# Transformer block with latent attention, window pooling, product-key experts and gated embedding

A Trainium2 kernel in raw Bass, and a series of changes to it. Each change is traced through the code, then its result is given.

The kernel streams numbered weight units through five engine programs that are ordered only by counted semaphores. For each unit `sp` loads two halves into `raw`, `act` writes the rounded copy `w_hi`, and `dve` (or `pool`, for three units) writes the remainder `w_lo`; `pe` then runs three matmul passes per block from one of two weight slots. Input units 0 to 12 are followed by head 0, two value units, four pooling matmuls, the third value unit and the remaining heads. Later phases run the output projection, the product-key search, 32 expert groups and the gated projection. Results leave the eight PSUM banks through `act` and `dve`, and counts such as `in_out`, `v_out`, `y_ready` and `e_scaled` tell `pe` when a bank may be overwritten.

## The inputs

The reference program's inputs, by name, type and shape:

~~~text
x: float32 [1, 512, 2048]
p: float32 [1, 1, 512, 256]
positions: int32 [1, 512]
mix_norm_g: float32 [1, 2048]
w_in: float32 [1, 2048, 1600]
pool_w: float32 [1, 4, 128, 128]
pool_scale: float32 [1, 512]
q_norm_g: float32 [1, 512]
w_uq: float32 [1, 512, 2304]
kv_norm_g: float32 [1, 512]
w_ukv: float32 [1, 512, 3072]
w_o: float32 [1, 2048, 2048]
ffn_norm_g: float32 [1, 2048]
peer_wq: float32 [1, 2048, 2048]
peer_sub_keys: float32 [1, 8, 2, 128, 128]
peer_u: float32 [1, 16384, 2048]
peer_v: float32 [1, 16384, 2048]
ple_norm_g: float32 [1, 2048]
ple_w_gate: float32 [1, 2048, 2048]
ple_w_proj: float32 [1, 256, 2048]
final_norm_g: float32 [2048]
~~~

## The kernel

This version passes the check below. Parts that the changes do not touch are left out, as marked.

~~~python
from contextlib import ExitStack
import concourse.bass as bass
import numpy as np
from concourse import mybir
F32 = mybir.dt.float32
F32R = mybir.dt.float32r
BF16 = mybir.dt.bfloat16
U32 = mybir.dt.uint32
I32 = mybir.dt.int32
ALU = mybir.AluOpType
ACT = mybir.ActivationFunctionType
AX = mybir.AxisListType
P = 128
T = 512
D = 2048
DC = D // P
TC = T // P
EPS = 1e-6
HEADS = 12
LC = 512 // P
QK = 192
SCALE = QK ** -0.5
WINDOWS = (2, 4, 8, 16)
PH = 8
TOPK = 16
NK = 128
HK = PH * TOPK
D_PLE = 256
U_IN = 0
N_IN = 13
U_HEAD0 = U_IN + N_IN
HEAD_HALF = 6
U_V = U_HEAD0 + 1
N_V = HEADS // 4
U_HEAD = U_V + N_V - 1
U_WO = U_HEAD + HEADS
U_WQ = U_WO + DC
GROUP = 4
N_GROUPS = NK // GROUP
U_ALONE = U_WQ + 2 * PH + 2 * (PH - 1)
ALONE = 3
U_BLOCK = U_ALONE + ALONE
U_PEER = U_WQ + 2 * PH + N_GROUPS
PER_GROUP = 7
N_PEER = PER_GROUP * N_GROUPS
U_PROJ = U_PEER + N_PEER
U_GATE = U_PROJ + 2
N_UNITS = U_GATE + DC
C_IDENT, C_IOTA, C_MASK, C_DUP = 0, 128, 256, 384
C_GAIN = 512
G_MIX, G_FFN, G_PLE, G_FIN, G_Q, G_KV, G_POOL = (C_GAIN + o for o in (0, 16, 32, 48, 64, 68, 72))
N_GAIN = 76
TB = 32
N_TB = T // TB
OH = 8
def build_block(nc, x_t, p_t, positions, gains, consts, rope_cols, pool_inv, w_in, pool_w, w_head, w_v,
                w_o, w_q, keys, u_t, v, w_proj, w_gate, out_t):
    ctx = ExitStack()
    with ctx:
        base = (nc.sbuf_base + 63) // 64 * 64
        h_dram = nc.dram_tensor("spilled_scores", (N_GROUPS, P, T), F32, kind="Internal").ap()
        g_dram = nc.dram_tensor("gate_matrix", (N_TB, P, NK, TB), F32, kind="Internal").ap()
        def at(name, offset, shape, dtype=F32):
            return nc.alloc_sbuf_tensor_at(name, shape, dtype, offset=base + offset)
        K = 1024
# ... lines 66 to 151 left out
        bank = [ctx.enter_context(nc.psum_tensor(f"bank{i}", [P, T], F32)) for i in range(8)]
        def sem(name):
            return ctx.enter_context(nc.semaphore(name))
# ... lines 155 to 236 left out
        PER_TOPK = 20
        ROPE_STEPS = 11
        ACC = DC + 1
        def a_slot(m, par):
            return m if m or not par else GROUP
        def head_block(j):
            return j if j < HEAD_HALF else j - HEAD_HALF + 8
        def chunk(tensor, n):
            if isinstance(n, int):
                return tensor[:, n, :]
            return tensor[:, bass.ds(n, 1), :].rearrange("p a t -> p (a t)")
        def peer_unit(g, k):
            return g * PER_GROUP + U_PEER + 1 + k
        def peer_slot(k, par):
            return (U_PEER + 1 + k + par) % 2
        ORDER = (1, 3, 2)
        def spilled(n):
            return n * GROUP + GROUP - 1
        block = ctx.enter_context(nc.Block())
        @block.sync
        def _(sp):
            def load_unit(u, halves, parts=(0, 1)):
                for s in parts:
                    if not isinstance(u, int) or u > 0:
                        sp.wait_ge(lo_ready, 2 * u - 1 + s)
                    dst, src = halves(s)
                    sp.dma_start(dst, src).then_inc(raw_loaded[s], 16)
            def packed(w, n):
                return lambda s: (raw[s][:, :, :], w[n, :, 8 * s:8 * s + 8, :])
            def v_part(g, quarter):
                vr = v.rearrange("(g m e) (q c) -> g q e m c", g=N_GROUPS, m=GROUP, q=4)
                return lambda s: (raw[s][:, :, :].rearrange("p (m c) e -> p m (c e)", m=2),
                                  vr[g, quarter, :, 2 * s:2 * s + 2, :])
            sp.dma_start(gain[:, :], gains).then_inc(small_in, 16)
            for i in range(4):
                if i < 2:
                    load_unit(0, packed(w_in, 0), parts=(i,))
                sp.dma_start(h[:, 4 * i:4 * i + 4, :], x_t[:, 4 * i:4 * i + 4, :]).then_inc(x_in[i], 16)
            sp.dma_start(ident[:, :], consts[:, C_IDENT:C_IDENT + P]).then_inc(const_in, 16)
            sp.dma_start(iota[:, :], consts[:, C_IOTA:C_IOTA + P]).then_inc(const_in, 16)
            sp.dma_start(mask_f[:, :], consts[:, C_MASK:C_MASK + P]).then_inc(const_in, 16)
            sp.dma_start(dup[:, :], consts[:, C_DUP:C_DUP + P]).then_inc(const_in, 16)
            sp.dma_start(rope_c[:, :], rope_cols).then_inc(const_in, 16)
# ... lines 280 to 298 left out
            sp.wait_ge(weights_used, U_WQ)
            sp.dma_start(k_all[:, :, :], keys).then_inc(keys_in, 16)
            load_unit(U_WQ + 1, packed(w_q, 1))
            with sp.Fori(1, PH) as i:
# ... lines 303 to 321 left out
            sp.wait_ge(spill_stored, 16 * N_GROUPS)
            def load_g(g, par):
                sp.dma_start(g_tile[par][:, :, :, :],
                             g_dram[:, :, bass.ds(g * GROUP, GROUP), :].rearrange("b j i t -> j b i t")
                             ).then_inc(g_in[par], 16)
                sp.dma_start(h_pre[par][:, :], h_dram[g]).then_inc(h_in[par], 16)
            def peer_group(g, par, first=False, last=False):
                if not first:
                    for m in range(1, GROUP - 1):
                        load_unit(peer_unit(g, m - 1), packed(u_t, g * GROUP + m))
                if first:
                    load_unit(peer_unit(g, 2), packed(u_t, (g + 1) * GROUP))
                    load_g(g + 1, 1 - par)
                elif not last:
                    sp.wait_ge(e_gated, GROUP * g)
                    load_g(g + 1, 1 - par)
                    load_unit(peer_unit(g, 2), packed(u_t, (g + 1) * GROUP))
                for q in range(4):
                    load_unit(peer_unit(g, 3 + q - (1 if last else 0)), v_part(g, q))
            load_g(0, 0)
            peer_group(0, 0, first=True)
            sp.dma_start(pt[:, :, :], p_t).then_inc(p_in, 16)
            peer_group(1, 1)
            with sp.Fori(1, N_GROUPS // 2 - 1) as g2:
                peer_group(2 * g2, 0)
                peer_group(2 * g2 + 1, 1)
            peer_group(N_GROUPS - 2, 0)
            peer_group(N_GROUPS - 1, 1, last=True)
            for n in range(2):
                load_unit(U_PROJ + n, packed(w_proj, n))
            with sp.Fori(0, DC) as n:
                load_unit(n + U_GATE, packed(w_gate, n))
            for i in range(DC // 2):
                sp.wait_ge(fin_ready, 2 * i + 2)
                sp.dma_start(out_t[:, 2 * i:2 * i + 2, :], proj[:, 2 * i:2 * i + 2, :]).then_inc(out_stored, 16)
            sp.wait_ge(out_stored, 16 * (DC // 2))
        @block.tensor
        def _(pe):
            def passes(out, blk, slot, m_hi, m_lo, first, last):
                pe.matmul(out, w_hi[slot][:, blk, :], m_hi, start=first, stop=False)
                pe.matmul(out, w_hi[slot][:, blk, :], m_lo, start=False, stop=False)
                return pe.matmul(out, w_lo[slot][:, blk, :], m_hi, start=False, stop=last)
            def half_in(u, s):
                pe.wait_ge(lo_ready, 2 * u + 1 + s)
            def unit(u, slot, out, x_hi, x_lo, before=None, quarter_done=None):
                for b in range(16):
                    if b % 8 == 0:
                        half_in(u, b // 8)
                    if before:
                        before(b)
                    mm = passes(out[:, :], b, slot, x_hi[:, b, :], x_lo[:, b, :], b == 0, b == 15)
                    if b == 15:
                        mm.then_inc(weights_used, 1)
                    if quarter_done and b % 4 == 3:
                        quarter_done(b // 4)
            def in_unit(u, slot):
                if not isinstance(u, int) or u >= 2:
                    pe.wait_ge(in_out, u - 1)
                unit(u, slot, bank[slot], x1_hi, x1_lo)
            unit(0, 0, bank[0], x1_hi, x1_lo, before=lambda b: pe.wait_ge(x1_ready, b + 1))
            def x_sum(quarter):
                if quarter == 1:
                    pe.wait_ge(pool_step, DC - 1)
                    pe.matmul(bank[7][:, :], ones[:, :], x_acc[:, :], start=True, stop=True).then_inc(stat_sum, 1)
            unit(1, 1, bank[1], x1_hi, x1_lo, quarter_done=x_sum)
            with pe.Fori(1, 3) as i:
                in_unit(2 * i, 0)
                in_unit(2 * i + 1, 1)
            def latent_sum(i):
                pe.wait_ge(lat_sq, i + 1)
                pe.wait_ge(stat_var, i + 1)
                for c in range(LC):
                    mm = pe.matmul(bank[7][:, :], ones[:, :], sq_l[:, c, :], start=(c == 0), stop=(c == LC - 1))
                mm.then_inc(stat_sum, 1)
            latent_sum(0)
            with pe.Fori(0, 2) as i:
# ... lines 398 to 400 left out
            pe.wait_ge(key_turned, 1)
            pe.matmul(bank[6][:, :], dup[:, :], key_p[:, :], start=True, stop=True).then_inc(key_sum, 1)
            in_unit(10, 0)
            in_unit(11, 1)
            in_unit(12, 0)
            def project(part, u, slot, out, lat):
                for c in range(LC):
                    blk = head_block(LC * part + c)
                    if blk % 8 == 0:
                        half_in(u, blk // 8)
                    mm = passes(out[:, :], blk, slot, l_hi[lat][:, c, :], l_lo[lat][:, c, :], c == 0, c == LC - 1)
                mm.then_inc((q_done, r_done, weights_used)[part], 1)
            def scores(hd):
                pe.wait_ge(act_proj, 2 * hd + 2)
                pe.wait_ge(dve_proj, hd + 1)
                for t in range(TC):
                    n = (t + 1) * P
                    ts = slice(t * P, n)
                    out = bank[2 + t]
                    pe.matmul(out[:, 0:n], q_n[:, ts], k_n[:, 0:n], start=True, stop=False)
                    pe.matmul(out[:, 0:n], q_r[:, ts], key_r[:, 0:n], start=False, stop=False)
                    pe.matmul(out[:, ts], ident_b[:, :], mask_b[:, :], start=False, stop=True)\
                      .then_inc(scores_done, 1)
# ... lines 424 to 456 left out
            pe.wait_ge(in_out, N_IN)
            project(0, U_HEAD0, U_HEAD0 % 2, bank[0], 0)
            project(1, U_HEAD0, U_HEAD0 % 2, bank[1], 0)
            pe.wait_ge(act_proj, 1)
            project(2, U_HEAD0, U_HEAD0 % 2, bank[0], 1)
            pe.wait_ge(key_ready, 1)
            def values(n):
                slot = (U_V + n) % 2
                for t in range(TC):
                    ts = slice(t * P, (t + 1) * P)
                    if n == N_V - 1 and t < 2:
                        pe.wait_ge(y_ready, 3 + t)
                    elif 4 * n + t >= 2:
                        pe.wait_ge(v_out, 4 * n + t - 1)
                    out = bank[6 + t % 2][:, :]
                    for c in range(LC):
                        if t == 0 and c % 2 == 0:
                            half_in(U_V + n, c // 2)
                        hi_c, lo_c = (w[slot][:, 4 * c:4 * c + 4, :].rearrange("p h d -> p (h d)") for w in (w_hi, w_lo))
                        pe.matmul(out, l_hi[1][:, c, ts], hi_c, start=(c == 0), stop=False)
                        pe.matmul(out, l_hi[1][:, c, ts], lo_c, start=False, stop=False)
                        mm = pe.matmul(out, l_lo[1][:, c, ts], hi_c, start=False, stop=(c == LC - 1))
                    mm.then_inc(v_made if t < TC - 1 else weights_used, 1)
            for n in range(N_V - 1):
                values(n)
            for g in range(4):
                pe.wait_ge(pooled, g + 1)
                if g < 2:
                    pe.wait_ge(v_out, 4 * (N_V - 1) - 1 + g)
                else:
                    pe.wait_ge(y_ready, g - 1)
                pe.matmul(bank[6 + g % 2][:, :], pool_wt[:, g, :], z[:, 9 + g, :], start=True, stop=True)\
                  .then_inc(pool_mixed, 1)
            values(N_V - 1)
            scores(0)
            with pe.Fori(0, (HEADS - 2) // 2) as i:
                for k in range(2):
                    head(2 * i + 1 + k, (U_HEAD + 1 + k) % 2, k)
            head(HEADS - 1, (U_HEAD + HEADS - 1) % 2, 0)
            def last_head(b):
# ... lines 497 to 499 left out
                if b == 13:
                    mix_head(HEADS - 1, 1)
                pe.wait_ge(y_ready, b + 1)
            pe.wait_ge(act_proj, 2 * HEADS)
            pe.wait_ge(dve_proj, HEADS)
# ... lines 505 to 518 left out
            pe.wait_ge(acc_step, ACC)
            pe.matmul(bank[7][:, :], ones[:, :], acc[:, :], start=True, stop=True).then_inc(stat_sum, 1)
            unit(U_WQ + 1, (U_WQ + 1) % 2, bank[1], x2_hi, x2_lo)
            pe.wait_ge(keys_in, 16)
# ... lines 523 to 573 left out
            unit(U_PEER, U_PEER % 2, bank[0], x2_hi, x2_lo, quarter_done=groups(N_TB - 1))
            def first_product(u, slot, b, scaled):
                if scaled is not None:
                    pe.wait_ge(e_scaled, scaled)
                unit(u, slot, bank[b], x2_hi, x2_lo)
            def second_product(g, par, q, u, slot, first=False):
                if q == 0:
                    pe.wait_ge(e_ready, GROUP * g + GROUP)
                half_in(u, 0)
                half_in(u, 1)
                for c in range(4):
                    if not (first and q == 0):
                        pe.wait_ge(v_added, 16 * g + 4 * q - 3 + c)
                    for m in range(GROUP):
                        a = a_slot(m, par)
                        mm = passes(bank[2 + c][:, :], 4 * m + c, slot, a_hi[a][:, :], a_lo[a][:, :],
                                    m == 0, m == GROUP - 1)
                    mm.then_inc(v_done if c < 3 else weights_used, 1)
            def peer_group(g, par, first=False, last=False):
                for k, scaled in enumerate((g * GROUP, g * GROUP + 1, g * GROUP + 2)[:2 if last else 3]):
                    first_product(peer_unit(g, k), peer_slot(k, par), (1 + k + par) % 2,
                                  None if first and k == 0 else scaled)
                for q in range(4):
                    k = 3 + q - (1 if last else 0)
                    second_product(g, par, q, peer_unit(g, k), peer_slot(k, par), first)
            peer_group(0, 0, first=True)
# ... lines 600 to 606 left out
            for n in range(DC):
# ... lines 608 to 610 left out
                if n >= 4:
                    pe.wait_ge(dve_proj_out if n % 2 else act_proj_out, n // 2 - 1)
                elif n >= 2:
                    pe.wait_ge(v_added, 16 * N_GROUPS - 5 + n)
                for c in range(2):
                    mm = passes(bank[n % 4][:, :], b + c, u % 2, pt_hi[:, c, :], pt_lo[:, c, :], c == 0, c == 1)
                mm.then_inc(weights_used if n % 8 == 7 else proj_done, 1)
            pe.wait_ge(x3_ready, DC)
            pe.wait_ge(act_proj_out, DC // 2)
            pe.wait_ge(dve_proj_out, DC // 2)
            unit(U_GATE, U_GATE % 2, bank[0], x2_hi, x2_lo)
            pe.wait_ge(acc_step, 2 * ACC)
            pe.matmul(bank[7][:, :], ones[:, :], acc[:, :], start=True, stop=True).then_inc(stat_sum, 1)
            unit(U_GATE + 1, (U_GATE + 1) % 2, bank[1], x2_hi, x2_lo)
            with pe.Fori(1, DC // 2) as i:
# ... lines 626 to 628 left out
            pe.wait_ge(acc_step, 3 * ACC)
            pe.matmul(bank[7][:, :], ones[:, :], acc[:, :], start=True, stop=True).then_inc(stat_sum, 1)
        @block.scalar
        def _(act):
            def hi(u, slot, halves=(0, 1), n=8):
                for s in halves:
                    act.wait_ge(raw_loaded[s], 16 * u + 16)
                    if s == 0 and not (isinstance(u, int) and u < 2):
                        act.wait_ge(weights_used, u - 1)
                    act.activation(w_hi[slot][:, 8 * s:8 * s + n, :], raw[s][:, 0:n, :], ACT.Copy)\
                       .then_inc(hi_ready, 1)
            def alone():
                act.wait_ge(small_in, 16)
            def std(k, buf):
                act.wait_ge(stat_var, k + 1)
                act.activation(buf[:, :], buf[:, :], ACT.Sqrt).then_inc(stat_std, 1)
            act.wait_ge(small_in, 16)
            for i in range(4):
                if i < 2:
                    hi(0, 0, halves=(i,))
                act.wait_ge(x_in[i], 16)
                for c in range(4 * i, 4 * i + 4):
                    act.activation(x1_hi[:, c, :], h[:, c, :], ACT.Copy, scale=gain[:, c:c + 1])\
                       .then_inc(x1_hi_ready, 1)
                if i == 3:
                    hi(1, 1)
                for c in range(4 * i, 4 * i + 4):
                    act.activation(sq_x[:, c, :], h[:, c, :], ACT.Square).then_inc(sq_ready, 1)
            act.wait_ge(rope_step, ROPE_STEPS)
            act.activation(table[:, :], ang[:, :], ACT.Sin).then_inc(rope_sin, 1)
            std(0, rinv)
            with act.Fori(0, 2) as i:
                hi(2 * i + 2, 0)
                hi(2 * i + 3, 1)
            def latent_sq(i):
                act.wait_ge(in_out, 4 * i + 4)
                act.activation(sq_l[:, :, :], z[:, 4 * i:4 * i + 4, :], ACT.Square).then_inc(lat_sq, 1)
            def latent_hi(i):
                for c in range(LC):
                    act.wait_ge(lat_norm, 4 * i + c + 1)
                    act.activation(l_hi[i][:, c, :], z[:, 4 * i + c, :], ACT.Copy).then_inc(lat_hi, 1)
            hi(6, 0)
            latent_sq(0)
# ... lines 672 to 681 left out
            act.wait_ge(key_sum, 1)
            act.activation(key_r[:, :], bank[6][:, :], ACT.Copy).then_inc(key_ready, 1)
            hi(U_HEAD0, U_HEAD0 % 2, n=HEAD_HALF)
            def head_q(hd):
                act.wait_ge(q_done, hd + 1)
                act.activation(q_n[:, :], bank[0][:, :], ACT.Copy, scale=SCALE).then_inc(act_proj, 1)
            def head_k(u):
                act.wait_ge(weights_used, u + 1)
                act.activation(k_n[:, :], bank[0][:, :], ACT.Copy).then_inc(act_proj, 1)
            def head_turned(hd, t):
                act.wait_ge(turned, 4 * hd + t + 1)
# ... lines 693 to 695 left out
            def head_mixed(hd, y):
                alone()
                act.wait_ge(mixed, hd + 1)
                act.activation(y, bank[6][:, :], ACT.Copy).then_inc(y_hi, 1)
            def head_exp(hd):
                for t in range(TC):
                    lo, n = t * (t + 1) // 2, t + 1
                    act.wait_ge(neg_ready, 4 * hd + t + 1)
                    act.activation(prob[:, lo:lo + n, :].rearrange("p c k -> p (c k)"), bank[2 + t][:, 0:n * P],
                                   ACT.Exp, bias=neg_max[:, t:t + 1], accum_out=row_sum[:, t:t + 1])\
                       .then_inc(exp_ready, 1)
            def head(hd, slot, n=HEAD_HALF):
                u = hd + U_HEAD
                hi(u + 1, 1 - slot, n=n)
                head_q(hd)
                head_turned(hd - 1, 1)
                head_k(u)
                head_turned(hd - 1, 3)
                head_exp(hd)
                head_mixed(hd - 1, chunk(x1_hi, hd + 3))
            hi(U_V, U_V % 2)
            head_q(0)
            head_k(U_HEAD0)
            for n in range(1, N_V):
                hi(U_V + n, (U_V + n) % 2)
            for g in range(4):
                act.wait_ge(pool_mixed, g + 1)
                act.activation(x1_hi[:, g, :], bank[6 + g % 2][:, :], ACT.Copy,
                               scale=gain[:, G_POOL - C_GAIN + g:G_POOL - C_GAIN + g + 1]).then_inc(pool_hi, 1)
            hi(U_HEAD + 1, (U_HEAD + 1) % 2, n=HEAD_HALF)
            head_exp(0)
            with act.Fori(0, (HEADS - 2) // 2) as i:
                for k in range(2):
                    head(2 * i + 1 + k, (U_HEAD + 1 + k) % 2)
            head(HEADS - 1, (U_HEAD + HEADS - 1) % 2, n=8)
            head_turned(HEADS - 1, 1)
# ... lines 732 to 831 left out
            def peer_group(g, par, first=False, last=False):
                p = g * GROUP + 1
                if first:
                    hi(peer_unit(g, 1), peer_slot(1, par))
                    gelu(0)
                    hi(peer_unit(g, 2), peer_slot(2, par))
                    gated_hi(0, a_slot(0, par))
                    activate(p, a_slot(1, par))
                else:
                    hi(peer_unit(g, 1), peer_slot(1, par))
                    activate(p, a_slot(1, par))
                    hi(peer_unit(g, 2), peer_slot(2, par))
                activate(p + 1, a_slot(3, par))
                activate(p + 2, a_slot(2, par))
                if not last:
                    hi(peer_unit(g, 3), peer_slot(3, par))
                    activate(p + 3, a_slot(0, 1 - par))
                for q in range(4):
                    k = 4 + q - (1 if last else 0)
                    hi(peer_unit(g, k), peer_slot(k, par))
                    if last:
                        for c in range(4 * q, 4 * q + 4):
                            third_hi(c)
            for s in range(2):
                act.wait_ge(g_stored[s], 16 * (N_TB // 2))
            peer_group(0, 0, first=True)
            act.wait_ge(p_in, 16)
            for c in range(2):
                act.activation(pt_hi[:, c, :], pt[:, c, :], ACT.Copy).then_inc(p_hi, 1)
            peer_group(1, 1)
            with act.Fori(1, N_GROUPS // 2 - 1) as g2:
# ... lines 863 to 865 left out
            peer_group(N_GROUPS - 1, 1, last=True)
            hi(U_PROJ + 1, (U_PROJ + 1) % 2)
            for n in range(0, DC, 2):
                if n == 8:
                    hi(U_GATE, U_GATE % 2)
                act.wait_ge(proj_done, n + 1 - n // 8)
                act.activation(proj[:, n, :], bank[n % 4][:, :], ACT.Copy).then_inc(act_proj_out, 1)
            hi(U_GATE + 1, (U_GATE + 1) % 2)
            std(4, rinv)
            def gate_out(n, k, more=True):
                if more:
                    hi(n + U_GATE + 1, (U_GATE + 1 + k) % 2)
                act.wait_ge(gate_pre, n + 1)
                act.activation(g_sig[:, :], g_pre[:, :], ACT.Sigmoid).then_inc(gate_sig, 1)
                alone()
                act.wait_ge(h_end, n + 1)
                act.activation(bank[2 + k][:, :], chunk(h, n), ACT.Square).then_inc(end_sq, 1)
# ... lines 883 to 892 left out
        def _(dve):
            def lo(u, slot, halves=(0, 1), n=8):
                for s in halves:
                    dve.wait_ge(hi_ready, 2 * u + s + 1)
                    dve.tensor_tensor(w_lo[slot][:, 8 * s:8 * s + n, :], raw[s][:, 0:n, :],
                                      w_hi[slot][:, 8 * s:8 * s + n, :].bitcast(F32), ALU.subtract)\
                       .then_inc(lo_ready, 1)
            def inverse(k, buf, n):
                dve.wait_ge(stat_sum, k + 1)
                dve.tensor_scalar(buf[:, :], bank[7][:, :], 1.0 / n, EPS, ALU.mult, ALU.add).then_inc(stat_var, 1)
                dve.wait_ge(stat_std, k + 1)
                dve.reciprocal(buf[:, :], buf[:, :]).then_inc(stat_inv, 1)
                dve.wait_ge(stat_inv, k + 1)
            dve.memset(ones[:, :], 1.0).then_inc(consts_done, 1)
            for c in range(DC):
                if c % 4 == 0 and c < 8:
                    lo(0, 0, halves=(c // 4,))
                dve.wait_ge(x1_hi_ready, c + 1)
                dve.scalar_tensor_tensor(x1_lo[:, c, :], h[:, c, :], gain[:, c:c + 1],
                                         x1_hi[:, c, :].bitcast(F32), ALU.mult, ALU.subtract).then_inc(x1_ready, 1)
            lo(1, 1)
            dve.wait_ge(const_in, 16 * 8)
            dve.tensor_copy(ident_b[:, :], ident[:, :]).then_inc(consts_done, 1)
            dve.tensor_copy(mask_b[:, :], mask_f[:, :]).then_inc(consts_done, 1)
            rope = [0]
            def rope_do(ins):
                rope[0] += 1
                ins.then_inc(rope_step, 1)
                dve.wait_ge(rope_step, rope[0])
            two_pi = 2 * np.pi
            c1 = 6.28125
# ... lines 924 to 931 left out
                rope_do(dve.scalar_tensor_tensor(ang[:, :], turn[:, :], -c, ang[:, :], ALU.mult, ALU.add))
            rope_do(dve.tensor_scalar(ang[:, :], ang[:, :], rope_c[:, 1:2], None, ALU.add))
            rope_do(dve.tensor_scalar(turn[:, :], ang[:, :], float(np.float32(np.pi)), -two_pi, ALU.is_gt, ALU.mult))
            rope_do(dve.tensor_tensor(ang[:, :], ang[:, :], turn[:, :], ALU.add))
            rope_do(dve.tensor_scalar(ang[:, :], ang[:, :], 3.1415925, -3.1415925, ALU.min, ALU.max))
            assert rope[0] == ROPE_STEPS
            inverse(0, rinv, D)
            def in_evict(u, slot):
                dve.wait_ge(weights_used, u + 1)
                dve.tensor_tensor(chunk(z, u), bank[slot][:, :], rinv[:, :], ALU.mult).then_inc(in_out, 1)
            def latent(i):
                inverse(i + 1, rinv_l, LC * P)
                for c in range(LC):
                    zc = z[:, 4 * i + c, :]
                    dve.scalar_tensor_tensor(zc, zc, gain[:, G_Q - C_GAIN + 4 * i + c:G_Q - C_GAIN + 4 * i + c + 1],
                                             rinv_l[:, :], ALU.mult, ALU.mult).then_inc(lat_norm, 1)
                for c in range(LC):
                    dve.wait_ge(lat_hi, 4 * i + c + 1)
                    dve.tensor_tensor(l_lo[i][:, c, :], z[:, 4 * i + c, :], l_hi[i][:, c, :].bitcast(F32),
                                      ALU.subtract).then_inc(lat_ready, 1)
            in_evict(0, 0)
            with dve.Fori(0, 2) as i:
# ... lines 954 to 966 left out
            dve.wait_ge(rope_sin, 1)
            dve.tensor_tensor(key_p[:, :], z[:, 8, :], table[:, :], ALU.mult).then_inc(key_turned, 1)
            lo(11, 1)
            latent(1)
# ... lines 971 to 975 left out
            def head_rv(hd):
                dve.wait_ge(r_done, hd + 1)
                dve.scalar_tensor_tensor(q_r[:, :], bank[1][:, :], SCALE, table[:, :], ALU.mult, ALU.mult)\
                   .then_inc(dve_proj, 1)
            def values_out(n):
                for t in range(TC):
                    if t < TC - 1:
                        dve.wait_ge(v_made, (TC - 1) * n + t + 1)
                    else:
                        dve.wait_ge(weights_used, U_V + n + 1)
                    dve.tensor_copy(v_all[:, 4 + 4 * n:8 + 4 * n, t * P:(t + 1) * P],
                                    bank[6 + t % 2][:, :].rearrange("p (h d) -> p h d", h=4)).then_inc(v_out, 1)
            def head_turned(hd, t):
                dve.wait_ge(turned, 4 * hd + t + 1)
                dve.tensor_copy(prob_t[:, 0:t + 1, t * P:(t + 1) * P],
                                bank[6][:, 0:(t + 1) * P].rearrange("p (c q) -> p c q", q=P)).then_inc(dve_turned, 1)
            def head_mixed(hd, n):
                dve.wait_ge(y_hi, hd + 1)
                dve.tensor_tensor(chunk(x1_lo, n), bank[6][:, :], chunk(x1_hi, n).bitcast(F32), ALU.subtract)\
                   .then_inc(y_ready, 1)
            def head_softmax(hd):
                for t in range(TC):
# ... lines 998 to 1003 left out
                for t in range(TC):
                    a = t * (t + 1) // 2
                    pt_ = prob[:, a:a + t + 1, :]
                    dve.tensor_scalar(pt_, pt_, row_inv[:, t:t + 1], None, ALU.mult).then_inc(prob_ready, 1)
            lo(U_V, U_V % 2)
            head_rv(0)
            for n in range(N_V - 1):
                lo(U_V + n + 1, (U_V + n + 1) % 2)
                values_out(n)
            for g in range(4):
                dve.wait_ge(pool_hi, g + 1)
                dve.scalar_tensor_tensor(x1_lo[:, g, :], bank[6 + g % 2][:, :],
                                         gain[:, G_POOL - C_GAIN + g:G_POOL - C_GAIN + g + 1],
                                         x1_hi[:, g, :].bitcast(F32), ALU.mult, ALU.subtract).then_inc(y_ready, 1)
            lo(U_HEAD + 1, (U_HEAD + 1) % 2, n=HEAD_HALF)
            values_out(N_V - 1)
            head_softmax(0)
            def head(hd, slot, n=HEAD_HALF):
                lo(hd + U_HEAD + 1, 1 - slot, n=n)
                head_rv(hd)
                head_turned(hd - 1, 0)
                head_turned(hd - 1, 2)
                head_softmax(hd)
                head_mixed(hd - 1, hd + 3)
# ... lines 1028 to 1056 left out
            def step_by_step(done):
                k = [0]
                def step(ins, max_next=False):
                    k[0] += 1
                    ins.then_inc(topk_step, 1)
                    if max_next:
                        before_max(topk_step, done + k[0])
                    else:
                        dve.wait_ge(topk_step, done + k[0])
                return step, k
# ... lines 1067 to 1069 left out
            LOWEST = -3.0e38
# ... lines 1071 to 1084 left out
            def half_topk(step, n, p):
                before_max(s_ready, n + 1)
                top16(step, t_v[p], t_i[p], s_f[p], s_cut, NK)
                step(dve.tensor_copy(t_if[p][:, :, :], t_i[p][:, :, :]))
            def best_pairs(step):
                step(dve.tensor_tensor(cand[:, :, :, :],
                                       t_v[0][:, :, :].unsqueeze(3).to_broadcast([P, TC, TOPK, TOPK]),
                                       t_v[1][:, :, :].unsqueeze(2).to_broadcast([P, TC, TOPK, TOPK]), ALU.add),
                     max_next=True)
                top16(step, b_v, b_pos, cand[:, :, :, :].rearrange("p t a b -> p t (a b)"), cand_cut, TOPK * TOPK)
            def keys_and_gates(step, hd):
                dve.tensor_tensor(b_exp[:, :, :], b_v[:, :, :], b_v[:, :, 0:1].to_broadcast([P, TC, TOPK]),
                                  ALU.subtract).then_inc(gate_in, 1)
                flat = b_pos[:, :, :].rearrange("p t k -> p (t k)")
                dve.tensor_scalar(pos_hl[0][:, :], flat, 4, None, ALU.logical_shift_right)
                step(dve.tensor_scalar(pos_hl[1][:, :], flat, 15, None, ALU.bitwise_and))
                for p in range(2):
                    dve.tensor_tensor(pick[p][:, :, :], pos_hl[p][:, :].unsqueeze(2).to_broadcast([P, TC * TOPK, TOPK]),
                                      iota[:, None, 0:TOPK].to_broadcast([P, TC * TOPK, TOPK]), ALU.is_equal)\
                       .then_inc(pick_ready, 1)
                dve.wait_ge(gate_exp, hd + 1)
                step(dve.tensor_reduce(b_sum[:, :], b_exp[:, :, :], AX.X, ALU.add))
                step(dve.reciprocal(b_inv[:, :], b_sum[:, :]))
                def chosen(i):
                    if isinstance(hd, int):
                        return sel[i][:, :, hd, :]
                    return sel[i][:, :, bass.ds(hd, 1), :].rearrange("p t a k -> p t (a k)")
                step(dve.tensor_tensor(chosen(2), b_exp[:, :, :], b_inv[:, :].unsqueeze(2).to_broadcast([P, TC, TOPK]),
                                       ALU.mult))
                dve.wait_ge(picked_ready, 2 * hd + 2)
                for p in range(2):
                    ins = dve.tensor_reduce(chosen(p), picked[p][:, :, :].rearrange("p (t k) m -> p t k m", t=TC),
                                            AX.X, ALU.add)
                step(ins)
# ... lines 1119 to 1132 left out
                best_pairs(step)
                query_out(2 * i + 1, 1, u + 2)
                lo(u + 4, U_WQ % 2)
                keys_and_gates(step, i - 1)
                assert k[0] == PER_TOPK
            step, k = step_by_step(PER_TOPK * (PH - 1))
            half_topk(step, 2 * PH - 2, 0)
            half_topk(step, 2 * PH - 1, 1)
            best_pairs(step)
            keys_and_gates(step, PH - 1)
            def one_hots(q, s, first=False):
                o = [P, OH, NK]
                if first and q == 0:
                    dve.wait_ge(lo_ready, 2 * U_BLOCK + 2)
                if not first:
                    dve.wait_ge(oh_g, q - 1)
                dve.tensor_tensor(one_i[s][:, :, :], iota[:, None, :].to_broadcast(o),
                                  hk_t[0][:, bass.ds(OH * q, OH)].unsqueeze(2).to_broadcast(o), ALU.is_equal)\
                   .then_inc(oh_i, 1)
                if not first:
# ... lines 1153 to 1167 left out
            def scale(j, m, par, n, u=None, b=None):
# ... lines 1169 to 1171 left out
                else:
                    dve.wait_ge(weights_used, u + 1)
                    scores = bank[b]
                dve.tensor_tensor(h_s[:, :], scores[:, :], rinv[:, :], ALU.mult).then_inc(e_scaled, 1)
            def gate(j, m, par, n):
                dve.wait_ge(e_gelu, j + 1)
# ... lines 1178 to 1188 left out
            def peer_group(g, g2, par, first=False, last=False):
                p = g * GROUP + 1
                if first:
                    lo(peer_unit(g, 1), peer_slot(1, par))
                    scale(0, 0, par, g2, U_PEER, 0)
                    lo(peer_unit(g, 2), peer_slot(2, par))
                    dve.wait_ge(e_gelu, 1)
                    scale(p, 1, par, g2, peer_unit(g, 0), 1)
                    gate(0, 0, par, g2)
                    dve.wait_ge(e_ready, 1)
                    gate(p, 1, par, g2)
                else:
                    lo(peer_unit(g, 1), peer_slot(1, par))
                    activated(p, 1, par, g2, peer_unit(g, 0), (1 + par) % 2)
                    lo(peer_unit(g, 2), peer_slot(2, par))
                activated(p + 1, 3, par, g2)
                activated(p + 2, 2, par, g2, peer_unit(g, 1), (2 + par) % 2)
                if not last:
                    lo(peer_unit(g, 3), peer_slot(3, par))
                    activated(p + 3, 0, 1 - par, g2 + par, peer_unit(g, 2), (3 + par) % 2)
                for q in range(4):
                    k = 3 + q - (1 if last else 0)
                    lo(peer_unit(g, k + 1), peer_slot(k + 1, par), halves=(0,))
                    for c in range(4):
                        if c < 3:
                            dve.wait_ge(v_done, 12 * g + 3 * q + c + 1)
                        else:
                            dve.wait_ge(weights_used, peer_unit(g, k) + 1)
                        hc = h[:, 4 * q + c, :]
                        dve.tensor_tensor(hc, bank[2 + c][:, :], hc, ALU.add).then_inc(v_added, 1)
                        if c == 0:
                            lo(peer_unit(g, k + 1), peer_slot(k + 1, par), halves=(1,))
                    if last:
                        for c in range(4 * q, 4 * q + 4):
                            third_lo(c)
# ... lines 1224 to 1254 left out
            def gate_out(n, k, more=True):
                if more:
                    lo(n + U_GATE + 1, (U_GATE + 1 + k) % 2)
                dve.wait_ge(weights_used, n + U_GATE + 1)
                dve.tensor_tensor(g_pre[:, :], bank[k][:, :], rinv[:, :], ALU.mult).then_inc(gate_pre, 1)
                dve.wait_ge(gate_sig, n + 1)
                dve.tensor_tensor(g_mul[:, :], g_sig[:, :], chunk(proj, n), ALU.mult).then_inc(gate_mul, 1)
                dve.wait_ge(gate_mul, n + 1)
                dve.tensor_tensor(chunk(h, n), chunk(h, n), g_mul[:, :], ALU.add).then_inc(h_end, 1)
                acc_add(2, n, 2 + k, end_sq)
# ... lines 1265 to 1275 left out
        def _(pool):
            for c in range(1, DC):
# ... lines 1278 to 1280 left out
                pool.tensor_tensor(x_acc[:, :], sq_x[:, 0, :] if c == 1 else x_acc[:, :], sq_x[:, c, :], ALU.add)\
                    .then_inc(pool_step, 1)
            steps = [0]
            def win_do(ins):
                steps[0] += 1
                ins.then_inc(win_step, 1)
                pool.wait_ge(win_step, steps[0])
            for g, w in enumerate(WINDOWS):
                if g:
                    pool.wait_ge(pooled, g)
                pool.wait_ge(in_out, 10 + g)
                src, i = z[:, 9 + g, :], 0
                for e in range(g + 1):
# ... lines 1294 to 1298 left out
                win_do(pool.tensor_tensor(win[i][:, 0:w], src[:, 0:w], p_inv[:, g, 0:w], ALU.mult))
                pool.tensor_tensor(z[:, 9 + g, :], win[i][:, :], z[:, 9 + g, :], ALU.subtract).then_inc(pooled, 1)
            def copy_v(hd, k):
                pool.tensor_copy(v_h[k][:, :, :].rearrange("p c d -> p (c d)"), chunk(v_all, hd + 4))\
                    .then_inc(v_copied, 1)
            pool.wait_ge(v_out, 4 * N_V)
            copy_v(0, 0)
            copy_v(1, 1)
            with pool.Fori(1, HEADS // 2) as i:
                for k in range(2):
                    pool.wait_ge(mixed, 2 * i + k - 1)
                    copy_v(2 * i + k, k)
            def keys(hd):
                for p in range(2):
                    pool.wait_ge(pick_ready, 2 * hd + p + 1)
                    pool.tensor_tensor(
                        picked[p][:, :, :].rearrange("p (t k) m -> p t k m", t=TC),
                        pick[p][:, :, :].rearrange("p (t k) m -> p t k m", t=TC),
                        t_if[p][:, :, :].unsqueeze(2).to_broadcast([P, TC, TOPK, TOPK]), ALU.mult)\
                        .then_inc(picked_ready, 1)
            with pool.Fori(0, PH - 1) as hd:
                keys(hd)
            for u in range(U_ALONE + 1, U_ALONE + ALONE + 1):
                for s in range(2):
                    pool.wait_ge(hi_ready, 2 * u + s + 1)
                    pool.wait_ge(lo_ready, 2 * u + s)
                    pool.tensor_tensor(w_lo[u % 2][:, 8 * s:8 * s + 8, :], raw[s][:, :, :],
                                       w_hi[u % 2][:, 8 * s:8 * s + 8, :].bitcast(F32), ALU.subtract)\
                        .then_inc(lo_ready, 1)
            keys(PH - 1)
            def gated(q, s, first=False):
                pool.wait_ge(oh_i, q + 1)
                if not first:
                    pool.wait_ge(g_done, 2 * q - 2)
                pool.tensor_tensor(one_g[s][:, :, :], one_i[s][:, :, :],
                                   hk_t[2][:, bass.ds(OH * q, OH)].unsqueeze(2).to_broadcast([P, OH, NK]), ALU.mult)\
                    .then_inc(oh_g, 1)
# ... lines 1336 to 1340 left out
            for c in range(DC):
                pool.wait_ge(h3_sq, c + 1)
                pool.wait_ge(acc_step, ACC + c + 1)
                pool.tensor_tensor(acc[:, :], acc[:, :], sq_h[c % 2][:, :], ALU.add).then_inc(acc_step, 1)
def _units(w, rows, cols):
    return np.ascontiguousarray(w.reshape(rows, P, cols, P).transpose(2, 1, 0, 3))
def _columns(g):
    return np.asarray(g).reshape(-1, P).T
# ... lines 1349 to 1356 left out
def _rope_columns():
    freq = np.float32(10000.0) ** (-np.arange(0, 64, 2, dtype=np.float32) / np.float32(64))
    phase = np.repeat(np.array([np.pi / 2, np.pi / 2, np.pi, 0.0]), 32)
    return np.stack([np.tile(freq, 4), phase], 1).astype(np.float32)
# ... lines 1361 to 1363 left out
def kernel(x, p, positions, mix_norm_g, w_in, pool_w, pool_scale, q_norm_g, w_uq, kv_norm_g, w_ukv, w_o,
# ... lines 1365 to 1397 left out
    aps = {n: nc.dram_tensor(f"in_{n}", v.shape, mybir.dt.from_np(v.dtype), kind="ExternalInput").ap()
           for n, v in arrays.items()}
    out = nc.dram_tensor("out_t", (P, DC, T), F32, kind="ExternalOutput").ap()
# ... lines 1401 to 1404 left out
~~~

## The check

Each version is built for the chip and then run in the instruction-level simulator with its race detector on. The run must end, and the outputs must be finite and agree with the reference within bounds. A version can fail by a data race (a PSUM bank conflict among them), a semaphore race, a deadlock, NaN or inf, wrong values, a read of memory that it has not written, or a refusal by the build. The simulator fills memory that was never written with NaN and refuses most reads of bytes that still belong to an earlier tile.

## Change 1, to the kernel above

~~~diff
--- before.py
+++ after.py
@@ -379,14 +379,12 @@
                     pe.wait_ge(in_out, u - 1)
                 unit(u, slot, bank[slot], x1_hi, x1_lo)
             unit(0, 0, bank[0], x1_hi, x1_lo, before=lambda b: pe.wait_ge(x1_ready, b + 1))
-            def x_sum(quarter):
-                if quarter == 1:
-                    pe.wait_ge(pool_step, DC - 1)
-                    pe.matmul(bank[7][:, :], ones[:, :], x_acc[:, :], start=True, stop=True).then_inc(stat_sum, 1)
-            unit(1, 1, bank[1], x1_hi, x1_lo, quarter_done=x_sum)
-            with pe.Fori(1, 3) as i:
-                in_unit(2 * i, 0)
+            pe.wait_ge(pool_step, DC - 1)
+            pe.matmul(bank[7][:, :], ones[:, :], x_acc[:, :], start=True, stop=True).then_inc(stat_sum, 1)
+            with pe.Fori(0, 2) as i:
                 in_unit(2 * i + 1, 1)
+                in_unit(2 * i + 2, 0)
+            in_unit(5, 1)
             def latent_sum(i):
                 pe.wait_ge(lat_sq, i + 1)
                 pe.wait_ge(stat_var, i + 1)
~~~

The change issues the `ones` by `x_acc` matmul between units 0 and 1 instead of inside unit 1, and regroups input units 1 to 5 into a loop and one call. Two things are to be checked: whether `pool_step` reaches `DC - 1` without any work of unit 1, and whether each `in_unit` call keeps its unit, slot and a reachable `in_out` wait.

`pool` increments `pool_step` once for each `c` from 1 to 15, so `DC - 1` = 15 is its whole total. It sums `sq_x`, which `act` writes. The last four squares stand behind `hi(1, 1)`, whose data `sp` loads after `lo_ready` 1 and 2, both given by `lo(0, 0, ...)` on `dve`. In the kernel above the same wait stood after block 7 of unit 1, and `unit` signals only at `b == 15`. Blocks 0 to 7 therefore gave no increment that `pool` could depend on, and the count reaches 15 without them. The matmul still gives the first `stat_sum`, which `inverse(0, rinv, D)` awaits.

The loop issues units 1, 2, 3, 4 in slots 1, 0, 1, 0, and `in_unit(5, 1)` follows, so slot equals `u % 2`. The `in_out` waits are 0, 1, 2, 3, 4. Zero holds at once. For `u` from 2 on, count `u - 1` covers the eviction of unit `u - 2`, the previous user of that bank, and `in_evict` for it awaits `weights_used` at `u - 1`, which that unit has given. Every wait is reachable.

Verdict: it passes the check.

Result: the version passed the check.

## Change 2, to the kernel above

~~~diff
--- before.py
+++ after.py
@@ -460,13 +460,11 @@
             pe.wait_ge(act_proj, 1)
             project(2, U_HEAD0, U_HEAD0 % 2, bank[0], 1)
             pe.wait_ge(key_ready, 1)
-            def values(n):
+            for n in range(N_V):
                 slot = (U_V + n) % 2
                 for t in range(TC):
                     ts = slice(t * P, (t + 1) * P)
-                    if n == N_V - 1 and t < 2:
-                        pe.wait_ge(y_ready, 3 + t)
-                    elif 4 * n + t >= 2:
+                    if 4 * n + t >= 2:
                         pe.wait_ge(v_out, 4 * n + t - 1)
                     out = bank[6 + t % 2][:, :]
                     for c in range(LC):
@@ -477,17 +475,14 @@
                         pe.matmul(out, l_hi[1][:, c, ts], lo_c, start=False, stop=False)
                         mm = pe.matmul(out, l_lo[1][:, c, ts], hi_c, start=False, stop=(c == LC - 1))
                     mm.then_inc(v_made if t < TC - 1 else weights_used, 1)
-            for n in range(N_V - 1):
-                values(n)
             for g in range(4):
                 pe.wait_ge(pooled, g + 1)
                 if g < 2:
-                    pe.wait_ge(v_out, 4 * (N_V - 1) - 1 + g)
+                    pe.wait_ge(v_out, 4 * N_V - 1 + g)
                 else:
                     pe.wait_ge(y_ready, g - 1)
                 pe.matmul(bank[6 + g % 2][:, :], pool_wt[:, g, :], z[:, 9 + g, :], start=True, stop=True)\
                   .then_inc(pool_mixed, 1)
-            values(N_V - 1)
             scores(0)
             with pe.Fori(0, (HEADS - 2) // 2) as i:
                 for k in range(2):
~~~

The change makes `pe` compute all `N_V` value units before the four pool mixing matmuls and adjusts their `v_out` waits, leaving the other engines as they are. Two things are to be checked: whether the `v_out` counts `pe` awaits can be reached with `dve` running `values_out(N_V - 1)` after its `pool_hi` waits, and whether `bank[6]` and `bank[7]` are read before each reuse.

`dve` runs `values_out(0)` and `values_out(1)`, which bring `v_out` to 8. Its next statements are the four `pool_hi` waits; `values_out(N_V - 1)` comes after them. On `pe`, the unit `n` = 2 now precedes mixing. Its waits are `4 * n + t - 1`: 7 for `t` = 0, 8 for `t` = 1, 9 for `t` = 2. The first two pass. The ninth increment belongs to `values_out(2)`.

That call waits behind `pool_hi` 1, which `act` gives after `pool_mixed` 1, which `pe` gives in the mixing loop behind the value units. So `pe` waits for `dve`, `dve` for `act`, and `act` for `pe`, with `v_out` at 8 and both `pool_mixed` and `pool_hi` at 0. `pool` also stays at its wait for `v_out` 12.

The banks themselves are guarded up to the mixing. Counts 7 and 8 cover the last reads of `bank[6]` and `bank[7]` from `n` = 1, and mixing `g` = 0 and 1 would await 11 and 12, the last reads from `n` = 2. That order of reuse is right, but the kernel deadlocks at count 9.

Verdict: it deadlocks.

Result: the version deadlocked.

~~~text
DeadlockException: Deadlock detected!
simulate(): machine quiescent with 58 timeline(s) still parked — deadlock:
  core 0 I-10170: parked on SemWait { wait: SyncWait { sync_type: semaphore, id: 140, ant_name: Some("v_out"), wait_mode: sem_ge_imm, wait_value: Some(12), wait_reg: None }, receive_overhead_ns: 35 }
  core 0 I-10171: parked on DeviceAcquire { device: Engine { engine: Pool, component: WAIT_STAGE }, role: OTHER, parts: DeviceParts { mask: 65535, mode: 0 } }
  core 0 I-10173: parked on DeviceAcquire { device: Engine { engine: Pool, component: WAIT_STAGE }, role: OTHER, parts: DeviceParts { mask: 65535, mode: 0 } }
  core 0 I-1700: parked on DeviceAcquire { device: Engine { engine: PE, component: WAIT_STAGE }, role: OTHER, parts: DeviceParts { mask: 65535, mode: 0 } }
[cut]
~~~

## Change 3, on top of change 1

~~~diff
--- before.py
+++ after.py
@@ -462,9 +462,7 @@
                 slot = (U_V + n) % 2
                 for t in range(TC):
                     ts = slice(t * P, (t + 1) * P)
-                    if n == N_V - 1 and t < 2:
-                        pe.wait_ge(y_ready, 3 + t)
-                    elif 4 * n + t >= 2:
+                    if 4 * n + t >= 2:
                         pe.wait_ge(v_out, 4 * n + t - 1)
                     out = bank[6 + t % 2][:, :]
                     for c in range(LC):
@@ -475,17 +473,14 @@
                         pe.matmul(out, l_hi[1][:, c, ts], lo_c, start=False, stop=False)
                         mm = pe.matmul(out, l_lo[1][:, c, ts], hi_c, start=False, stop=(c == LC - 1))
                     mm.then_inc(v_made if t < TC - 1 else weights_used, 1)
-            for n in range(N_V - 1):
-                values(n)
             for g in range(4):
                 pe.wait_ge(pooled, g + 1)
                 if g < 2:
-                    pe.wait_ge(v_out, 4 * (N_V - 1) - 1 + g)
+                    pe.wait_ge(v_out, 4 * N_V - 1 + g)
                 else:
                     pe.wait_ge(y_ready, g - 1)
                 pe.matmul(bank[6 + g % 2][:, :], pool_wt[:, g, :], z[:, 9 + g, :], start=True, stop=True)\
                   .then_inc(pool_mixed, 1)
-            values(N_V - 1)
             scores(0)
             with pe.Fori(0, (HEADS - 2) // 2) as i:
                 for k in range(2):
@@ -588,7 +583,7 @@
                                     m == 0, m == GROUP - 1)
                     mm.then_inc(v_done if c < 3 else weights_used, 1)
             def peer_group(g, par, first=False, last=False):
-                for k, scaled in enumerate((g * GROUP, g * GROUP + 1, g * GROUP + 2)[:2 if last else 3]):
+                for k, scaled in enumerate((g * GROUP - 1, g * GROUP + 1, g * GROUP + 2)[:2 if last else 3]):
                     first_product(peer_unit(g, k), peer_slot(k, par), (1 + k + par) % 2,
                                   None if first and k == 0 else scaled)
                 for q in range(4):
~~~

The change removes the two calls of `values` around the pool mixing, edits the `v_out` and `y_ready` waits there, and lowers the first `e_scaled` wait of `peer_group` by one. Two things are to be checked: whether the value matmuls are still issued for every `n` so that `v_made` and `v_out` advance, and whether each `first_product` bank has been read by `scale` before reuse.

The value matmuls, with their `then_inc` on `v_made` and on `weights_used` for units 14 to 16, are the body of `def values(n)`. The diff deletes both lines that call it, `values(n)` in the loop and `values(N_V - 1)`, and leaves the definition. `pe` goes from `key_ready` to mixing `g` = 0 and waits for `v_out` at 4 * 3 - 1 = 11.

`dve` increments `v_out` in `values_out`, whose first wait is `v_made` 1. `v_made` stays 0, so `v_out` stays 0 and `pe` stops. The others follow: `act` needs `weights_used` 15 for `hi` of unit 16 but has 14, `sp` needs `lo_ready` 33 for unit 17 but has 32, and `pool` waits for `v_out` 12.

The lowered `e_scaled` wait is not the fault. The bank of a group's first product last held `peer_unit(g - 1, 1)`. Before reusing it, `pe` finishes `second_product` of group `g - 1`, which awaits `v_added` up to 16 * (g - 1) + 12. `dve`, a strict FIFO, gives those after `activated(p + 2, ...)` on that unit. Execution stops long before this phase.

Verdict: it deadlocks.

Result: the version deadlocked.

~~~text
DeadlockException: Deadlock detected!
simulate(): machine quiescent with 29 timeline(s) still parked — deadlock:
  core 0 I-10015: parked on SemWait { wait: SyncWait { sync_type: semaphore, id: 140, ant_name: Some("v_out"), wait_mode: sem_ge_imm, wait_value: Some(12), wait_reg: None }, receive_overhead_ns: 35 }
  core 0 I-10016: parked on DeviceAcquire { device: Engine { engine: Pool, component: WAIT_STAGE }, role: OTHER, parts: DeviceParts { mask: 65535, mode: 0 } }
  core 0 I-10018: parked on DeviceAcquire { device: Engine { engine: Pool, component: WAIT_STAGE }, role: OTHER, parts: DeviceParts { mask: 65535, mode: 0 } }
  core 0 I-1568: parked on DeviceAcquire { device: Engine { engine: PE, component: WAIT_STAGE }, role: OTHER, parts: DeviceParts { mask: 65535, mode: 0 } }
[cut]
~~~
